# A change to a kernel

A Trainium2 kernel in raw Bass. Each change is traced through the code before it is run; then its result is given, and at the end why.

## The inputs

From the reference program:

~~~python
D_MODEL = 2048
BATCH = 1
SEQ = 256
DEPTH = 1
HEAD_DIM = 128
N_FOX_HEADS = 8
N_MOBA_HEADS = 8
FOX_WIDTH = N_FOX_HEADS * HEAD_DIM
MOBA_WIDTH = N_MOBA_HEADS * HEAD_DIM
MIX_WIDTH = FOX_WIDTH + MOBA_WIDTH
FOX_Q_BLOCK = 128
MOBA_BLOCK = 256
MOBA_TOPK = 3
MOBA_Q_CHUNK = 32
REL_BUCKETS = 32
REL_MAX_DIST = 128
N_GROUPS = 4
EXPERTS_PER_GROUP = 4
N_EXPERTS = N_GROUPS * EXPERTS_PER_GROUP
EXPERT_TOPK = 2
D_EXPERT = 512
EPS = 1e-6
NEG = -1e30
kernel_name = 'hymba_fox_moba_hmoe_layer'
_drawn_inputs = setup_inputs
def setup_inputs(seed: int = 0) -> dict:
    key = jax.random.key(seed)
    ks = jax.random.split(key, 20)
    f32 = jnp.float32
    L = DEPTH
    nrm = jax.random.normal
    x = nrm(ks[0], (BATCH, SEQ, D_MODEL), f32)
    attn_norm_g = 1.0 + 0.02 * nrm(ks[1], (L, D_MODEL), f32)
    w_qkv = nrm(ks[2], (L, D_MODEL, 3 * MIX_WIDTH), f32) * D_MODEL ** -0.5
    w_fg = nrm(ks[3], (L, D_MODEL, N_FOX_HEADS), f32) * (0.1 * D_MODEL ** -0.5)
    w_in = jnp.concatenate([w_qkv, w_fg], axis=-1)
    b_forget = 4.0 + 0.5 * nrm(ks[4], (L, N_FOX_HEADS), f32)
    fox_out_norm_g = 1.0 + 0.02 * nrm(ks[5], (L, FOX_WIDTH), f32)
    moba_out_norm_g = 1.0 + 0.02 * nrm(ks[6], (L, MOBA_WIDTH), f32)
    rel_bias = 0.5 * nrm(ks[7], (N_MOBA_HEADS, REL_BUCKETS), f32)
    w_out = nrm(ks[8], (L, MIX_WIDTH, D_MODEL), f32) * MIX_WIDTH ** -0.5
    ffn_norm_g = 1.0 + 0.02 * nrm(ks[9], (L, D_MODEL), f32)
    w_group_router = nrm(ks[10], (L, D_MODEL, N_GROUPS), f32) * D_MODEL ** -0.5
    b_group_router = 0.01 * nrm(ks[11], (L, N_GROUPS), f32)
    w_expert_router = nrm(ks[12], (L, D_MODEL, N_GROUPS, EXPERTS_PER_GROUP), f32) * D_MODEL ** -0.5
    b_expert_router = 0.01 * nrm(ks[13], (L, N_GROUPS, EXPERTS_PER_GROUP), f32)
    w_gate = nrm(ks[14], (L, N_EXPERTS, D_MODEL, D_EXPERT), f32) * D_MODEL ** -0.5
    w_up = nrm(ks[15], (L, N_EXPERTS, D_MODEL, D_EXPERT), f32) * D_MODEL ** -0.5
    w_down = nrm(ks[16], (L, N_EXPERTS, D_EXPERT, D_MODEL), f32) * D_EXPERT ** -0.5
    final_norm_g = 1.0 + 0.02 * nrm(ks[17], (D_MODEL,), f32)
    return {'x': x, 'attn_norm_g': attn_norm_g, 'w_in': w_in, 'b_forget': b_forget,
            'fox_out_norm_g': fox_out_norm_g, 'moba_out_norm_g': moba_out_norm_g, 'rel_bias': rel_bias,
            'w_out': w_out, 'ffn_norm_g': ffn_norm_g, 'w_group_router': w_group_router,
            'b_group_router': b_group_router, 'w_expert_router': w_expert_router,
            'b_expert_router': b_expert_router, 'w_gate': w_gate, 'w_up': w_up, 'w_down': w_down,
            'final_norm_g': final_norm_g}
def setup_inputs(seed=0):
    import zlib
    import numpy as np
    out = dict(_drawn_inputs(seed))
    spreads = {}
    factors = {'fox_out_norm_g': 11.647,
     'moba_out_norm_g': 11.44,
     'b_group_router': 27.175,
     'b_expert_router': 62.211,
     'final_norm_g': 7.968,
     'ffn_norm_g': 8.0}
    for name, (base, spread) in spreads.items():
        noise = np.random.default_rng([zlib.crc32(name.encode()), seed]).standard_normal(out[name].shape)
        drawn = base * np.exp(spread * noise) if base else spread * noise
        out[name] = jnp.asarray(drawn.astype(out[name].dtype))
    for name, factor in factors.items():
        out[name] = (out[name] * factor).astype(out[name].dtype)
    return out
~~~

## The kernel

This version passes the check below. Parts that the changes do not touch are left out, as marked.

~~~python
from contextlib import ExitStack
import numpy as np
import concourse.bass as bass
from concourse import mybir
ALU = mybir.AluOpType
ACT = mybir.ActivationFunctionType
AX = mybir.AxisListType
F32 = mybir.dt.float32
F32R = mybir.dt.float32r
I32 = mybir.dt.int32
P = 128
T = 256
HALF = T // P
D = 2048
KD = D // P
HD = 128
HEADS = 16
FOX = 8
GROUP_H = 4
HEAD_GROUPS = HEADS // GROUP_H
NE = 16
F = 512
KF = F // P
CAP = 64
PAIRS = NE // 2
# ... lines 26 to 28 left out
NEG = -1e30
BUCKETS = 32
SCALE = HD ** -0.5
# ... lines 32 to 40 stand in the diff
SLOTS_PAIR = 2 * (2 * KD // KPS + KF * D // SLOT)
SLOTS_PASS = PAIRS * SLOTS_PAIR
N_HALVES = 2 * (SLOTS_IN + SLOTS_OUT)
SPLITS = 4
HALF_SLOT = SLOT // 2
assert SLOTS_QKV % RING == 0 and 2 * SLOTS_PAIR % MOE_RING == 0
COLS, C_N = {}, 0
for _name, _n in (("gT", 3 * KD), ("relT", HEADS), ("onehot", 384), ("ident", P), ("tri", P), ("ones", P),
                  ("strict", P), ("window", CAP), ("ramp", 4), ("steps", 4), ("wf", KD * FOX + 24),
                  ("wr", KD * (NG + NE) + 12), ("bf", HALF * FOX), ("rb", HALF * (NG + NE)), ("add4", NG + NE)):
# ... lines 51 to 54 left out
def small_table(i):
# ... lines 56 to 70 left out
    put("gT", gains.reshape(3 * KD, P).T)
    put("wf", i["w_in"][0, :, 3 * D:].reshape(KD, P, FOX).transpose(1, 0, 2))
    routers = np.concatenate([i["w_group_router"][0], i["w_expert_router"][0].reshape(D, NE)], 1)
    put("wr", routers.reshape(KD, P, NG + NE).transpose(1, 0, 2))
# ... lines 75 to 91 left out
def layer(nc, x_in, xT_in, small_in, w_in, w_out, w_gate, w_up, w_down, g_final, out):
    ctx = ExitStack()
    with ctx:
        def sem(name):
            return ctx.enter_context(nc.semaphore(name))
# ... lines 97 to 109 left out
        extra = sb("extra", [P, 4, SLOT])
        gfin = sb("gfin", [P, D])
        sg = sb("sg", [P, F])
        hid = sb("hid", [P, F])
        hidT = sb("hidT", [P, KF, P])
        pickD = sb("pickD", [P, HALF, 2 * CAP])
        pickW = sb("pickW", [P, HALF, 2 * CAP])
        y_sum = sb("y_sum", [P, HALF, D])
        early_a = sb("early_a", [P, 4, SLOT])
# ... lines 119 to 126 left out
        early_b = sb("early_b", [P, 2, SLOT])
        ring = sb("ring", [P, RING, SLOT])
# ... lines 129 to 134 left out
        xeT = heads[:, :].rearrange("p (k s) -> p k s", k=KD)
# ... lines 136 to 138 left out
        y_slots = rows[:, :]
        small = sb("small", [P, C_N])
        def of(name, rows_=P):
# ... lines 142 to 144 left out
        window, ramp, gT = of("window"), of("ramp"), of("gT")
# ... lines 146 to 151 left out
        pickWT = sb("pickWT", [P, T])
# ... lines 153 to 173 left out
        bank = [ctx.enter_context(nc.psum_tensor(f"bank{i}", [P, 512], F32)) for i in range(8)]
        xT_in_s = [sem(f"xT_loaded{c}") for c in range(4)]
        x_loaded, gfin_loaded = sem("x_loaded"), sem("gfin_loaded")
        first_half_in = sem("first_half_in")
        parts_ready = sem("parts_ready")
        parts_moved = sem("parts_moved")
        first_loaded, small_loaded = sem("first_loaded"), sem("small_loaded")
        slot_in = [sem(f"slot_in{s}") for s in range(RING)]
# ... lines 182 to 187 stand in the diff
        band_stored, c_stored, bias_loaded = sem("band_stored"), sem("c_stored"), sem("bias_loaded")
        bias_ready = sem("bias_ready")
        squares = sem("squares")
# ... lines 191 to 205 left out
        routed_pe, pass_ready = sem("routed_pe"), sem("pass_ready")
        y_begun = sem("y_begun")
        pickD_ready, pickW_ready = sem("pickD_ready"), sem("pickW_ready")
# ... lines 209 to 215 stand in the diff
        out_ready, out_stored = sem("out_ready"), sem("out_stored")
        window_ready = sem("window_ready")
        dve_step, act_step = sem("dve_step"), sem("act_step")
# ... lines 219 to 224 left out
        gT_cols = COLS["gT"].start
        OUT_ORDER = [(kind, cb, 2 * kind + j) for kind in range(2) for cb in range(4) for j in range(2)]
        GATHER_BANKS = (6, 7, 4, 5)
        LAST_BANKS = (0, 1, 6, 7)
# ... lines 229 to 240 stand in the diff
            def __init__(self, eng, own):
                self.eng, self.own, self.n = eng, own, 0
            def __call__(self, ins):
# ... lines 244 to 246 left out
        def half_block(n):
            s, part = divmod(n, 2)
            return s, s % RING, slice(part * HALF_SLOT, (part + 1) * HALF_SLOT)
        @block.sync
        def _(sp):
            def qkv_load(hg, s, first):
                b, j = divmod(s, KD // KPS)
                kind, half = divmod(hg, 2) if first else (hg // 2, hg % 2)
                col = kind * 3072 + half * 512 + b * 1024
                if not first or s >= RING:
                    sp.wait_ge(halves_split, 2 * (hg * SLOTS_QKV + s - RING + 1))
                sp.dma_start(ring[:, s % RING, :].rearrange("p (k n) -> p k n", k=KPS),
                             w_in_v[:, j, :, bass.ds(col, 512)]).then_inc(slot_in[s % RING], 16)
            sp.dma_start(small[:, 0:FIRST_COLS], small_in[:, 0:FIRST_COLS]).then_inc(first_loaded, 16)
            def xT_load(c):
                sp.dma_start(xT[:, 4 * c:4 * c + 4, :], xT_in[:, 4 * c:4 * c + 4, :]).then_inc(xT_in_s[c], 16)
            xT_load(0)
            for part, landed in enumerate((first_half_in, slot_in[0])):
                sp.dma_start(ring[:, 0, part * HALF_SLOT:(part + 1) * HALF_SLOT].rearrange("p (k n) -> p k n", k=2),
                             w_in_v[:, 0, 2 * part:2 * part + 2, 0:512]).then_inc(landed, 16)
# ... lines 267 to 271 left out
            sp.dma_start(small[:, FIRST_COLS:], small_in[:, FIRST_COLS:]).then_inc(small_loaded, 16)
            for s in range(3, SLOTS_QKV):
                qkv_load(0, s, True)
                if s == 4:
                    for h in range(HALF):
                        sp.dma_start(x[:, h, :], x_in[0, h * P:(h + 1) * P, :]).then_inc(x_loaded, 16)
# ... lines 278 to 294 stand in the diff
                sp.dma_start(ring[:, n % RING, :].rearrange("p (k n) -> p k n", k=KPS),
                             w_out_v[:, j, :, cb * 512:(cb + 1) * 512]).then_inc(slot_in[n % RING], 16)
# ... lines 297 to 317 stand in the diff
            sp.wait_ge(pass_ready, 1)
            passes = sp.value_load(n_pass[0:1, 0:1], min_val=1, max_val=T // CAP)
            with sp.If(passes > 1):
                with sp.Fori(1, passes) as p:
                    with sp.Fori(0, PAIRS // 2) as body:
                        body_loads(body, p * SLOTS_PASS + body * (2 * SLOTS_PAIR))
            for n in range(4):
                h, cols = n // 2, slice(n % 2 * (D // 2), (n % 2 + 1) * (D // 2))
                sp.wait_ge(out_ready, n + 1)
                sp.dma_start(out[0, h * P:(h + 1) * P, cols], x[:, h, cols]).then_inc(out_stored, 16)
            sp.wait_ge(out_stored, 16 * 4)
        @block.scalar
        def _(act):
            own = Own(act, act_step)
            for s in (exps_ready, gate_read, y_moved_act, t_moved):
                act.sem_inc(s, FREE)
# ... lines 334 to 336 left out
            def high(h, n):
# ... lines 338 to 341 left out
                else:
                    act.wait_ge(slot_in[at], 16 * (SLOTS_QKV // RING * h + s // RING + 1))
                if not (isinstance(h, int) and done < SPLITS):
                    act.wait_ge(halves_used, done - SPLITS + 1)
                nc.scalar.activation(w_hi[:, n % SPLITS, :], ring[:, at, cols], ACT.Copy).then_inc(halves_hi, 1)
            act.wait_ge(first_loaded, 16)
            for k in range(KD):
                if k % 4 == 0:
                    act.wait_ge(xT_in_s[k // 4], 16)
                nc.scalar.activation(hT_hi[:, k, :], xT[:, k, :], ACT.Copy,
                                     scale=gT[:, k:k + 1]).then_inc(hT_hi_ready, 1)
# ... lines 353 to 355 left out
            def attend(h, s):
                g = h - 1
                def turned(a):
                    act.wait_ge(t_full, FREE + 4 * g + a + 1)
                    act.wait_ge(pv_full, FREE + 4 * g + a)
                    nc.scalar.activation(prT[:, :], bank[7][:, 0:3 * P], ACT.Copy).then_inc(t_moved, 1)
                def exps(a):
                    act.wait_ge(nmx_ready, 4 * g + a + 1)
                    act.wait_ge(t_full, FREE + 4 * g + a)
# ... lines 365 to 368 left out
                def outputs(a):
                    n = 4 * g + a
                    act.wait_ge(pv_full, FREE + n + 1)
                    act.wait_ge(sq_added, 1 + n)
                    src = bank[4 + a % 2][:, 0:T]
                    nc.scalar.activation(oT_hi[:, bass.ds(n, 1), :].rearrange("p o t -> p (o t)"), src, ACT.Copy,
                                         scale=small[:, bass.ds(gT_cols + KD + n, 1)])
                    nc.scalar.activation(sq[:, :], src, ACT.Square).then_inc(o_hi_ready, 1)
# ... lines 377 to 382 left out
            def period(h, s, attending):
# ... lines 384 to 387 left out
                if s == SLOTS_QKV - 1:
                    act.wait_ge(halves_used, 2 * SLOTS_QKV * h + 2 * s + 2)
                    if attending:
                        act.wait_ge(pv_full, FREE + 4 * h)
# ... lines 392 to 408 left out
            with act.Fori(1, HEAD_GROUPS) as h:
# ... lines 410 to 418 left out
            def new_xT(cb):
                act.wait_ge(xt_full, 2 * cb + 1)
                nc.scalar.activation(newT[:, 4 * cb:4 * cb + 2, :], tokens_of(bank[XT_BANK[cb]][:, :]),
                                     ACT.Copy).then_inc(xt_moved_act, 1)
            for i in range(SLOTS_OUT):
                if i in (12, 14):
                    new_xT(i // 2 - 6)
                if 2 * i + 4 < 2 * SLOTS_OUT:
# ... lines 427 to 429 left out
                if 2 * i + 5 < 2 * SLOTS_OUT:
# ... lines 431 to 438 left out
            new_x(3)
            new_xT(3)
            root(4)
# ... lines 442 to 470 stand in the diff
                                     accum_out=ssq[:, 12 + n:13 + n]).then_inc(squares, 1)
                if n == 5:
                    root(5, slice(0, 1))
            root(6, slice(1, 2))
        @block.gpsimd
        def _(pool):
# ... lines 477 to 480 left out
            for w, n, gains in ((wf, FOX, gT[:, 0:KD]), (wr, NG + NE, gT[:, 2 * KD:3 * KD])):
                by_block = w[:, 0:KD * n].rearrange("p (k n) -> p k n", k=KD)
                nc.gpsimd.tensor_tensor(by_block, by_block, gains.unsqueeze(2).to_broadcast([P, KD, n]),
                                        ALU.mult).then_inc(wsmall_ready, 1)
# ... lines 485 to 494 left out
            def group_bias(g):
                pool.wait_ge(bias_loaded, 32 * (g + 1))
                if g:
                    pool.wait_ge(s_moved, FREE + 4 * g)
# ... lines 499 to 508 left out
            for n in range(HEADS):
                pool.wait_ge(o_hi_ready, n + 1)
                pool.wait_ge(sq_added, 1 + n)
                dst = sqs[:, n // FOX, :]
# ... lines 513 to 526 stand in the diff
                    beside()
                dve.wait_ge(ms_ready, k)
                dve.wait_ge(sd_ready, k + (k > 4))
                guess, error = r0[:, cols], r1[:, cols]
                own(nc.vector.reciprocal(guess, sd[:, cols]))
                own(nc.vector.tensor_tensor(error, guess, guess, ALU.mult))
                own(nc.vector.tensor_tensor(error, error, ms[:, cols], ALU.mult))
                own(nc.vector.tensor_scalar(error, error, -0.5, 1.5, ALU.mult, ALU.add))
                own(nc.vector.tensor_tensor(rs[:, k - 1 if row is None else row, cols], guess, error, ALU.mult))
            def low(h, n):
# ... lines 537 to 539 left out
                ins = nc.vector.tensor_tensor(w_lo[:, n % SPLITS, :], ring[:, at, cols],
                                              w_hi[:, n % SPLITS, :].bitcast(F32), ALU.subtract)
                ins.then_inc(halves_split, 1)
            dve.wait_ge(small_pe, 1)
            nc.vector.tensor_copy(band, bank[7][0:HEADS, 0:384]).then_inc(small_dve, 1)
            for k in range(KD):
                dve.wait_ge(hT_hi_ready, k + 1)
                nc.vector.scalar_tensor_tensor(out=hT_lo[:, k, :], in0=xT[:, k, :], scalar=gT[:, k:k + 1],
                                               in1=hT_hi[:, k, :].bitcast(F32), op0=ALU.mult,
# ... lines 549 to 552 left out
            def attend(h, s, part):
                g = h - 1
                def scores(a):
# ... lines 556 to 558 left out
                    dve.wait_ge(exps_ready, FREE + 4 * g + a)
# ... lines 560 to 564 left out
                    dve.wait_ge(s_moved, FREE + 4 * g + a + 1)
# ... lines 566 to 568 left out
                def probs(a):
                    dve.wait_ge(exps_ready, FREE + 4 * g + a + 1)
                    nc.vector.reciprocal(rinv[:, :], rsum[:, :]).then_inc(pr_ready, 1)
                    dve.wait_ge(pr_ready, FREE + 2 * (4 * g + a) + 1)
# ... lines 573 to 589 left out
            def by_head(h, s, dst, first_bank, scale, moved):
                dve.wait_ge(halves_used, 2 * SLOTS_QKV * h + 2 * s)
                for n in range(2):
                    nc.vector.tensor_tensor(dst[:, 2 * n:2 * n + 2, :], tokens_of(bank[first_bank + n][:, :]),
                                            scale[:, :].unsqueeze(1).to_broadcast([P, 2, T]),
                                            ALU.mult).then_inc(moved, 1)
# ... lines 596 to 649 left out
            def add_out(kind, cb):
                i = OUT_ORDER.index((kind, cb, 2 * kind + 1))
                dve.wait_ge(halves_used, 2 * (SLOTS_IN + i + 1))
# ... lines 653 to 662 left out
            for i in range(SLOTS_OUT):
# ... lines 664 to 675 left out
                if i in (1, 8):
                    dve.wait_ge(sums_full, 1 + i // 8)
                    rsqrt(2 + i // 8, bank[5 if i == 1 else 7][:, 256:258], D // 2)
                    dve.sem_inc(sums_read, 1)
# ... lines 680 to 701 left out
            best1, best2, first = rt[:, :, 40:44], rt[:, :, 44:48], rt[:, :, 48:52]
# ... lines 703 to 709 left out
            dve.wait_ge(parts_ready, 1)
            nc.vector.tensor_copy(hid[:, 0:T], bank[4][:, 0:T]).then_inc(parts_moved, 1)
# ... lines 712 to 721 left out
            step(TT(hot1, hit, per_group(first), ALU.is_equal), TT(g_hot, g_hit, per_half(g_first), ALU.is_equal))
            for h in range(HALF):
                last = nc.vector.scalar_tensor_tensor(
                    out=rt[:, h, 100:116], in0=rt[:, h, 68:84], scalar=NEG, in1=rt[:, h, 4:20], op0=ALU.mult,
# ... lines 726 to 729 left out
            step(TT(hit, hit, ramp44, ALU.mult))
            step(TR(first, hit, AX.X, ALU.max))
            step(TT(hot2, hit, per_group(first), ALU.is_equal))
            step(TT(hot1, hot1, hot2, ALU.add))
            TT(wide_mask, hot1, per_group(g_hot), ALU.mult).then_inc(small_dve, 1)
# ... lines 735 to 739 left out
            step(TT(exp_e, exp_e, per_group(e_sum), ALU.mult))
            step(TT(exp_e, exp_e, hot1, ALU.mult))
# ... lines 742 to 744 left out
            own(nc.vector.scalar_tensor_tensor(out=pos[:, :, 0:NE], in0=ranks, scalar=1.0, in1=mask[:, :, :],
                                               op0=ALU.add, op1=ALU.mult))
# ... lines 747 to 750 left out
            def pick(dst, pair, ready):
                for half in range(HALF):
                    for e in range(2):
                        n = 2 * pair + e
                        n = slice(n, n + 1) if isinstance(n, int) else bass.ds(n, 1)
                        weight = rs[:, 3, half:half + 1] if dst is pickD else comb[:, half, n]
                        last = nc.vector.tensor_scalar(dst[:, half, e * CAP:(e + 1) * CAP], window, pos[:, half, n],
                                                       weight, ALU.is_equal, ALU.mult)
                last.then_inc(ready, 1)
            pick(pickD, 0, pickD_ready)
            step(TR(e_sum, exp_e, AX.X, ALU.add))
            step(nc.vector.reciprocal(e_sum, e_sum))
            step(TT(e_sum, e_sum, g_hot, ALU.mult))
            step(TT(e_sum, e_sum, per_half(g_sum), ALU.mult))
            step(TT(weight, exp_e, per_group(e_sum), ALU.mult),
                 nc.vector.tensor_scalar(pos[:, :, NE:], pos[:, :, 0:2], -float(CAP), None, ALU.add))
# ... lines 767 to 806 stand in the diff
                dve.wait_ge(squares, HALF + 8 + 4 * (h + 1))
                own(nc.vector.tensor_reduce(ssq[:, 20 + h:21 + h], ssq[:, 12 + 4 * h:16 + 4 * h], AX.X, ALU.add))
            def finish(h, part):
                cols = slice(part * (D // 2), (part + 1) * (D // 2))
                nc.vector.scalar_tensor_tensor(out=x[:, h, cols], in0=y_sum[:, h, cols], scalar=rs[:, 4, h:h + 1],
                                               in1=gfin[:, cols], op0=ALU.mult, op1=ALU.mult).then_inc(out_ready, 1)
# ... lines 813 to 817 left out
            dve.wait_ge(gfin_loaded, 16)
# ... lines 819 to 821 left out
            finish(1, 0)
            finish(1, 1)
        @block.tensor
# ... lines 825 to 830 stand in the diff
                nc.tensor.matmul(dst, hi, rhs_of(rhs[1]), start=False, stop=False)
                return nc.tensor.matmul(dst, lo, rhs_of(rhs[0]), start=False, stop=last)
            def half_product(h, n, lhs, dst, k0, k_first, k_last):
                pe.wait_ge(halves_split, 2 * SLOTS_QKV * h + n + 1)
                for half in range(HALF):
                    for kk in range(2):
                        last = split_product(bank[dst + half][:, :], lhs, (w_hi, w_lo), k0 + kk,
# ... lines 838 to 840 left out
                last.then_inc(halves_used, 1)
            def narrow_product(dst, tokens, w, n, ks, first, last):
                for k in ks:
                    quad = slice(k % 4 * QUAD, (k % 4 + 1) * QUAD)
                    ins = nc.tensor.matmul(dst[quad, 0:T], w[:, k * n:k * n + QUAD], tokens[:, k, :],
                                           start=k < first + 4, stop=k > last - 4)
                return ins
            def add_quarters(dst, parts, n):
                for half in range(HALF):
                    ins = nc.tensor.matmul(dst[:, half * QUAD:half * QUAD + n], parts[:, half * P:(half + 1) * P],
# ... lines 851 to 855 left out
            def attend(h, s):
                g = h - 1
                def scores(a):
# ... lines 859 to 861 left out
                    pe.wait_ge(s_moved, FREE + 4 * g + a)
                    for qt in range(HALF):
                        dst = bank[6][:, 0:P] if qt == 0 else bank[6][:, P:3 * P]
                        n = (qt + 1) * P
                        last = nc.tensor.matmul(dst, qT[:, a, qt * P:n], kT[:, a, 0:n], start=True, stop=True)
                    last.then_inc(s_full, 1)
                def values(a):
                    pe.wait_ge(t_moved, FREE + 4 * g + a + 1)
                    pe.wait_ge(v_moved, 2 * h)
                    if a >= 2:
                        pe.wait_ge(o_moved, FREE + 4 * g + a - 1)
                    dst, v = bank[4 + a % 2], v_tok[:, :, a * HD:(a + 1) * HD]
                    nc.tensor.matmul(dst[:, 0:T], v[:, 0], prT[:, 0:T], start=True, stop=False)
                    nc.tensor.matmul(dst[:, P:T], v[:, 1], prT[:, T:T + P], start=False,
                                     stop=True).then_inc(pv_full, 1)
                def turn(a):
                    pe.wait_ge(pr_ready, FREE + 2 * (4 * g + a) + 2)
                    pe.wait_ge(t_moved, FREE + 4 * g + a)
# ... lines 880 to 888 left out
            def turned_product(h, n, dst, k0):
                pe.wait_ge(halves_split, 2 * SLOTS_QKV * h + n + 1)
                for kk in range(2):
                    k = k0 + kk
                    for a in range(GROUP_H):
                        to = bank[dst + a // 2][:, a % 2 * T:(a % 2 + 1) * T]
# ... lines 895 to 900 left out
                last.then_inc(halves_used, 1)
            def period(h, s, attending):
                b, j = divmod(s, KD // KPS)
                if attending and j == 0:
                    pe.wait_ge((q_moved, k_moved, v_moved)[b], 2 * h)
                    if b == 2:
                        pe.wait_ge(o_moved, FREE + 4 * h)
# ... lines 908 to 916 left out
            for s in range(SLOTS_QKV):
# ... lines 918 to 920 left out
                if s == 3:
                    pe.wait_ge(small_loaded, 16)
                    pe.wait_ge(wsmall_ready, 1)
                    narrow_product(bank[6], xT, wf, FOX, range(KD), 0, KD - 1).then_inc(small_pe, 1)
# ... lines 925 to 957 left out
            def route(cb):
# ... lines 959 to 961 left out
                return narrow_product(bank[4], newT, wr, NG + NE, range(4 * cb, 4 * cb + 4), 0, KD - 1)
            for i, (kind, cb, j) in enumerate(OUT_ORDER):
                dst = OUT_BANKS[kind, cb]
                if j == 2 * kind:
# ... lines 966 to 968 left out
                    elif (kind, cb) in ((0, 2), (0, 3)):
                        pe.wait_ge(fox_added, 2 * cb - 2)
                    elif (kind, cb) in ((1, 2), (1, 3)):
                        pe.wait_ge(fox_added, 2 * cb + 2)
                    if (kind, cb) == (1, 0):
                        pe.wait_ge(o_moved, FREE + HEADS)
                    if (kind, cb) == (1, 1):
                        pe.wait_ge(sums_read, 2)
                for part in range(2):
                    half_product(HEAD_GROUPS, 2 * i + part, (oT_hi, oT_lo), dst, KPS * j + 2 * part, 8 * kind,
# ... lines 979 to 996 left out
            route(3).then_inc(parts_ready, 1)
            pe.wait_ge(parts_moved, 1)
            add_quarters(bank[5], hid, NG + NE).then_inc(routed_pe, 1)
            pe.wait_ge(small_dve, 7)
            masks = mask[:, :, :].rearrange("p h e -> p (h e)")
            nc.tensor.matmul(bank[1][:, 0:2 * NE], strict, masks, start=True, stop=False, skip_group_check=True)
            nc.tensor.matmul(bank[1][:, NE:3 * NE], ones, masks, start=False, stop=False, skip_group_check=True)
            nc.tensor.matmul(bank[1][:, 2 * NE:3 * NE], ones, mask[:, 0, :], start=False, stop=True,
# ... lines 1005 to 1016 stand in the diff
                    if c == 2:
                        pe.wait_ge(y_moved_dve, FREE + 2 * q)
                    for k in range(4):
                        for half in range(HALF):
                            kd = 4 * c + k
                            last = nc.tensor.matmul(bank[GATHER_BANKS[c]][:, k * P:(k + 1) * P],
                                                    x[:, half, kd * P:(kd + 1) * P], pickD[:, half, :],
                                                    start=(half == 0), stop=(half == HALF - 1))
                    last.then_inc(g_full, 1)
                gather(0)
                for m in range(2):
                    for j in range(KD // KPS):
                        if m == 0 and j < 3:
                            gather(j + 1)
                        if m == 0:
                            pe.wait_ge(g_moved, 4 * q + j + 1)
                        if j == 0:
                            pe.wait_ge((gate_read, hid_ready)[m], FREE + q)
                        at = 2 * (m * (KD // KPS) + j)
                        s = [landed(at + e) for e in range(2)]
                        for k in range(KPS):
                            kd = KPS * j + k
                            for e in range(2):
                                last = nc.tensor.matmul(bank[m][e * CAP:(e + 1) * CAP, :],
                                                        xeT[:, kd, e * CAP:(e + 1) * CAP],
                                                        s[e][:, k * 512:(k + 1) * 512],
# ... lines 1043 to 1058 stand in the diff
                        last.then_inc(wt_full, 1)
                pe.wait_ge(hid_ready, FREE + q + 1)
                for k in range(KF):
                    last = nc.tensor.transpose(bank[6][:, k * P:(k + 1) * P], hid[:, k * P:(k + 1) * P], ident)
                last.then_inc(hidT_full, 1)
                pe.wait_ge(hidT_moved, q + 1)
                pe.wait_ge(wt_moved, q + 1)
                for k in range(KF):
                    s = [landed(2 * (2 * KD // KPS + k) + e) for e in range(2)]
                    for cb in range(4):
                        for e in range(2):
                            last = nc.tensor.matmul(bank[2 + cb][e * CAP:(e + 1) * CAP, :],
                                                    hidT[:, k, e * CAP:(e + 1) * CAP],
                                                    s[e][:, cb * 512:(cb + 1) * 512],
# ... lines 1073 to 1089 stand in the diff
    import concourse.bacc as bacc
    from concourse.bass_utils import run_bass_kernel_spmd
    nc = bacc.Bacc("TRN2", target_bir_lowering=False, num_devices=1)
    i = {n: np.asarray(a) for n, a in inputs.items()}
    arrays = {
        "x": i["x"],
        "xT": i["x"][0].T.reshape(KD, P, T).transpose(1, 0, 2),
        "small": small_table(i),
        "w_in": i["w_in"], "w_out": i["w_out"], "w_gate": i["w_gate"], "w_up": i["w_up"], "w_down": i["w_down"],
        "g_final": i["final_norm_g"],
# ... lines 1100 to 1107 left out
~~~

## The check

Each version is built for the chip and then run in the instruction-level simulator with its race detector on. The run must end, and the outputs must be finite and agree with the reference within bounds. A version can fail by a data race, a semaphore race, a deadlock, NaN or inf, wrong values, a read of memory that it has not written, or a refusal by the build. The simulator fills memory that was never written with NaN and refuses most reads of bytes that still belong to an earlier tile.

## Change 1, to the kernel above

~~~diff
--- before.py
+++ after.py
@@ -32,9 +32,11 @@
 SLOT = 2048
 RING = 6
 MOE_RING = 16
+ONCE = 4
 EARLY = 6
 KPS = SLOT // 512
 FREE = 1
+SCATTERS = 8
 SLOTS_QKV = 3 * KD // KPS
 SLOTS_IN = HEAD_GROUPS * SLOTS_QKV
 SLOTS_OUT = (D // 512) * KD // KPS
@@ -182,6 +184,7 @@
         halves_hi, halves_split = sem("halves_hi"), sem("halves_split")
         halves_used = sem("halves_used")
         moe_in = [sem(f"moe_in{s}") for s in range(MOE_RING)]
+        once_in = [sem(f"once_in{s}") for s in range(ONCE)]
         moe_used = sem("moe_used")
         hT_hi_ready, hT_ready = sem("hT_hi_ready"), sem("hT_ready")
         wsmall_ready = sem("wsmall_ready")
@@ -209,7 +212,6 @@
         g_full, g_moved = sem("g_full"), sem("g_moved")
         hidT_full, hidT_moved = sem("hidT_full"), sem("hidT_moved")
         scat_full, scat_moved = sem("scat_full"), sem("scat_moved")
-        y_zero = sem("y_zero")
         wt_full, wt_moved = sem("wt_full"), sem("wt_moved")
         gate_read, hid_ready = sem("gate_read"), sem("hid_ready")
         y_moved_act, y_moved_dve = sem("y_moved_act"), sem("y_moved_dve")
@@ -229,12 +231,18 @@
         LAST_ORDER = (0, 2, 1, 3)
         XT_BANK = {0: 4, 1: 6, 2: 6, 3: 0}
         OUT_BANKS = {(0, 0): 0, (0, 1): 2, (0, 2): 0, (0, 3): 2, (1, 0): 4, (1, 1): 6, (1, 2): 0, (1, 3): 2}
-        def moe_slot(j):
-            s = j % MOE_RING
+        def moe_slot(j, first=False):
+            if first and MOE_RING <= j < MOE_RING + ONCE:
+                s = j - MOE_RING
+                return (y_sum[:, 0, :], y_sum[:, 1, :], gfin[:, :], y_slots)[s], once_in[s], 0
+            turn, s = divmod(j if first and j < MOE_RING else j - ONCE, MOE_RING)
             if s < EARLY:
-                return early_a[:, s, :] if s < 4 else early_b[:, s - 4, :]
-            s -= EARLY
-            return ring[:, (SLOTS_IN + SLOTS_OUT + s) % RING, :] if s < RING else extra[:, s - RING, :]
+                to = early_a[:, s, :] if s < 4 else early_b[:, s - 4, :]
+            elif s < EARLY + RING:
+                to = ring[:, (SLOTS_IN + SLOTS_OUT + s - EARLY) % RING, :]
+            else:
+                to = extra[:, s - EARLY - RING, :]
+            return to, moe_in[s], turn
         def tokens_of(cols):
             return cols.rearrange("p (k t) -> p k t", k=2)
         class Own:
@@ -278,17 +286,17 @@
             with sp.Fori(1, HEAD_GROUPS) as hg:
                 for s in range(SLOTS_QKV):
                     qkv_load(hg, s, False)
-            def moe_load(j, pair, j_in_pair):
+            def moe_load(j, pair, j_in_pair, first=False):
                 c, e = divmod(j_in_pair, 2)
                 n = KD // KPS
                 w, c = ((w_gate_v, c), (w_up_v, c - n), (w_down_v, c - 2 * n))[min(c // n, 2)]
                 src = w[:, bass.ds(2 * pair + e, 1), c]
-                dst = moe_slot(j)
+                dst, landed, _ = moe_slot(j, first)
                 if w is w_down_v:
                     src = src.rearrange("p o d -> p (o d)")
                 else:
                     dst, src = dst.rearrange("p (k f) -> p k f", k=KPS), src.rearrange("p o k f -> p (o k) f")
-                sp.dma_start(dst, src).then_inc(moe_in[j % MOE_RING], 16)
+                sp.dma_start(dst, src).then_inc(landed, 16)
             for i, (_, cb, j) in enumerate(OUT_ORDER):
                 n = SLOTS_IN + i
                 sp.wait_ge(halves_split, 2 * (n - RING + 1))
@@ -297,21 +305,25 @@
                 if i == 7:
                     sp.wait_ge(halves_used, 2 * SLOTS_IN)
                 if i in (7, 9):
-                    moe_load(i - 7, 0, i - 7)
-                    moe_load(i - 6, 0, i - 6)
+                    moe_load(i - 7, 0, i - 7, True)
+                    moe_load(i - 6, 0, i - 6, True)
                 if i == 12:
                     sp.wait_ge(pv_full, FREE + HEADS)
-                    moe_load(4, 0, 4)
-                    moe_load(5, 0, 5)
+                    moe_load(4, 0, 4, True)
+                    moe_load(5, 0, 5, True)
             def body_loads(body, base, first=False):
                 for j in range(EARLY if first else 0, 2 * SLOTS_PAIR):
-                    if not first or j >= MOE_RING:
+                    if first and j < EARLY + RING:
+                        sp.wait_ge(halves_split, 2 * (SLOTS_IN + SLOTS_OUT - RING + 1 + j - EARLY))
+                    elif first and j < MOE_RING + ONCE:
+                        sp.wait_ge(halves_used, N_HALVES)
+                        if j == MOE_RING + ONCE - 1:
+                            sp.wait_ge(parts_ready, 1)
+                    elif first and j < 2 * MOE_RING + ONCE:
+                        sp.wait_ge(moe_used, j - ONCE - MOE_RING + 1)
+                    else:
                         sp.wait_ge(moe_used, base + (j - MOE_RING + 1))
-                    elif j < EARLY + RING:
-                        sp.wait_ge(halves_split, 2 * (SLOTS_IN + SLOTS_OUT - RING + 1 + j - EARLY))
-                    else:
-                        sp.wait_ge(halves_used, N_HALVES)
-                    moe_load(j, 2 * body + j // SLOTS_PAIR, j % SLOTS_PAIR)
+                    moe_load(j, 2 * body + j // SLOTS_PAIR, j % SLOTS_PAIR, first)
             body_loads(0, 0, True)
             with sp.Fori(1, PAIRS // 2) as body:
                 body_loads(body, body * (2 * SLOTS_PAIR))
@@ -442,29 +454,31 @@
             act.wait_ge(small_dve, 8)
             nc.scalar.activation(less[:, :, :], less[:, :, :], ACT.Exp).then_inc(small_act, 1)
             act.wait_ge(pass_ready, 1)
-            act.dma_start(gfin[:, :], g_final.partition_broadcast(P)).then_inc(gfin_loaded, 16)
-            for h in range(HALF):
-                nc.scalar.activation(y_sum[:, h, :], x[:, h, :], ACT.Copy).then_inc(y_begun, 1)
             passes = act.value_load(n_pass[0:1, 0:1], min_val=1, max_val=T // CAP)
-            with act.Fori(0, passes) as p:
-                with act.Fori(0, PAIRS) as i:
-                    q = p * PAIRS + i
-                    base = q * SLOTS_PAIR
-                    act.wait_ge(moe_used, base + 8)
-                    act.wait_ge(hid_ready, FREE + q)
-                    nc.scalar.activation(sg[:, :], bank[0][:, :], ACT.Silu).then_inc(gate_read, 1)
-                    act.wait_ge(hidT_full, q + 1)
-                    nc.scalar.activation(hidT[:, :, :].rearrange("p k s -> p (k s)"), bank[6][:, :],
-                                         ACT.Copy).then_inc(hidT_moved, 1)
-                    act.wait_ge(moe_used, base + SLOTS_PAIR)
-                    for cb in range(2):
-                        nc.scalar.activation(y_slots[:, cb * 512:(cb + 1) * 512], bank[2 + cb][:, :],
-                                             ACT.Copy).then_inc(y_moved_act, 1)
+            def pair(q, first=False):
+                base = q * SLOTS_PAIR
+                act.wait_ge(moe_used, base + 8)
+                act.wait_ge(hid_ready, FREE + q)
+                nc.scalar.activation(sg[:, :], bank[0][:, :], ACT.Silu).then_inc(gate_read, 1)
+                act.wait_ge(hidT_full, q + 1)
+                nc.scalar.activation(hidT[:, :, :].rearrange("p k s -> p (k s)"), bank[6][:, :],
+                                     ACT.Copy).then_inc(hidT_moved, 1)
+                if first:
+                    act.dma_start(gfin[:, :], g_final.partition_broadcast(P)).then_inc(gfin_loaded, 16)
+                    for h in range(HALF):
+                        nc.scalar.activation(y_sum[:, h, :], x[:, h, :], ACT.Copy).then_inc(y_begun, 1)
+                act.wait_ge(moe_used, base + SLOTS_PAIR)
+                for cb in range(2):
+                    nc.scalar.activation(y_slots[:, cb * 512:(cb + 1) * 512], bank[2 + cb][:, :],
+                                         ACT.Copy).then_inc(y_moved_act, 1)
+            pair(0, True)
+            with act.Fori(1, passes * PAIRS) as q:
+                pair(q)
             nc.scalar.activation(sd[:, :], ms[:, :], ACT.Sqrt).then_inc(sd_ready, 1)
             for n in range(8):
                 h, cb = divmod(n, 4)
                 cb = LAST_ORDER[cb]
-                act.wait_ge(scat_moved, passes * (8 * PAIRS) + n + 1)
+                act.wait_ge(scat_moved, passes * (SCATTERS * PAIRS) + n + 1)
                 if n >= 2:
                     act.wait_ge(squares, HALF + 8 + n - 1)
                 nc.scalar.activation((sg, hid)[n % 2][:, :], y_sum[:, h, cb * 512:(cb + 1) * 512], ACT.Square,
@@ -513,14 +527,12 @@
                 nc.gpsimd.tensor_tensor(dst, dst, sq[:, :], ALU.add).then_inc(sq_added, 1)
                 if n % GROUP_H == GROUP_H - 1 and n < HEADS - 1:
                     group_bias(n // GROUP_H + 1)
-            nc.gpsimd.memset(pickWT[:, :], 0.0)
-            pool.wait_ge(parts_ready, 1)
-            nc.gpsimd.memset(y_slots, 0.0).then_inc(y_zero, 1)
         @block.vector
         def _(dve):
             own = Own(dve, dve_step)
             for s in (s_moved, y_moved_dve, hid_ready, pr_ready, o_moved):
                 dve.sem_inc(s, FREE)
+            dve.sem_inc(scat_moved, SCATTERS)
             def rsqrt(k, sums, width, row=None, cols=slice(0, 2), beside=None):
                 nc.vector.tensor_scalar(ms[:, cols], sums, 1.0 / width, EPS, ALU.mult, ALU.add).then_inc(ms_ready, 1)
                 if beside:
@@ -767,40 +779,49 @@
             step(nc.vector.tensor_copy(comb[:, :, NE:], comb[:, :, 0:2]))
             dve.wait_ge(pass_ready, 1)
             passes = dve.value_load(n_pass[0:1, 0:1], min_val=1, max_val=T // CAP)
-            with dve.Fori(0, passes) as p:
-                with dve.Fori(0, PAIRS) as i:
-                    q = p * PAIRS + i
-                    base = q * SLOTS_PAIR
-                    for c in range(4):
-                        dve.wait_ge(g_full, 4 * q + c + 1)
-                        nc.vector.tensor_tensor(
-                            xeT[:, 4 * c:4 * c + 4, :],
-                            bank[GATHER_BANKS[c]][:, :].rearrange("p (k s) -> p k s", k=4),
-                            gT[:, 2 * KD + 4 * c:2 * KD + 4 * c + 4].unsqueeze(2).to_broadcast([P, 4, P]),
-                            ALU.mult).then_inc(g_moved, 1)
-                    dve.wait_ge(wt_full, FREE + q)
-                    pick(pickW, i, pickW_ready)
+            def pair(q, i, first=False):
+                base = q * SLOTS_PAIR
+                for c in range(4):
+                    dve.wait_ge(g_full, 4 * q + c + 1)
+                    nc.vector.tensor_tensor(
+                        xeT[:, 4 * c:4 * c + 4, :],
+                        bank[GATHER_BANKS[c]][:, :].rearrange("p (k s) -> p k s", k=4),
+                        gT[:, 2 * KD + 4 * c:2 * KD + 4 * c + 4].unsqueeze(2).to_broadcast([P, 4, P]),
+                        ALU.mult).then_inc(g_moved, 1)
+                dve.wait_ge(wt_full, FREE + q)
+                pick(pickW, i, pickW_ready)
+                if not first:
                     dve.wait_ge(y_begun, HALF)
                     for n in range(8):
                         cb, h = divmod(n, HALF)
-                        dve.wait_ge(scat_full, 8 * q + n + 1)
+                        dve.wait_ge(scat_full, SCATTERS * q + n + 1)
                         part = y_sum[:, h, cb * 512:(cb + 1) * 512]
                         nc.vector.tensor_tensor(part, part, bank[7 - n % 2][:, :], ALU.add).then_inc(scat_moved, 1)
-                    dve.wait_ge(wt_full, FREE + q + 1)
-                    nc.vector.tensor_copy(pickWT[:, :], bank[2][:, 0:T]).then_inc(wt_moved, 1)
-                    dve.wait_ge(gate_read, FREE + q + 1)
-                    dve.wait_ge(moe_used, base + 16)
-                    nc.vector.tensor_tensor(hid[:, :], sg[:, :], bank[1][:, :], ALU.mult).then_inc(hid_ready, 1)
-                    pick(pickD, i + 1, pickD_ready)
-                    dve.wait_ge(moe_used, base + SLOTS_PAIR)
-                    for cb in range(2, 4):
-                        nc.vector.tensor_copy(y_slots[:, cb * 512:(cb + 1) * 512],
-                                              bank[2 + cb][:, :]).then_inc(y_moved_dve, 1)
+                dve.wait_ge(wt_full, FREE + q + 1)
+                nc.vector.tensor_copy(pickWT[:, :], bank[2][:, 0:T]).then_inc(wt_moved, 1)
+                dve.wait_ge(gate_read, FREE + q + 1)
+                dve.wait_ge(moe_used, base + 16)
+                nc.vector.tensor_tensor(hid[:, :], sg[:, :], bank[1][:, :], ALU.mult).then_inc(hid_ready, 1)
+                pick(pickD, i + 1, pickD_ready)
+                dve.wait_ge(moe_used, base + SLOTS_PAIR)
+                for cb in range(2, 4):
+                    nc.vector.tensor_copy(y_slots[:, cb * 512:(cb + 1) * 512],
+                                          bank[2 + cb][:, :]).then_inc(y_moved_dve, 1)
+            def next_window(p):
                 nc.vector.tensor_scalar(window, window, float(CAP), None, ALU.add).then_inc(window_ready, 1)
                 dve.wait_ge(window_ready, p + 1)
+            pair(0, 0, True)
+            with dve.Fori(1, PAIRS) as i:
+                pair(i, i)
+            next_window(0)
+            with dve.If(passes > 1):
+                with dve.Fori(1, passes) as p:
+                    with dve.Fori(0, PAIRS) as i:
+                        pair(p * PAIRS + i, i)
+                    next_window(p)
             def add_last(n):
                 h, cb = n // 4, LAST_ORDER[n % 4]
-                dve.wait_ge(scat_full, passes * (8 * PAIRS) + n + 1)
+                dve.wait_ge(scat_full, passes * (SCATTERS * PAIRS) + n + 1)
                 part = y_sum[:, h, cb * 512:(cb + 1) * 512]
                 nc.vector.tensor_tensor(part, part, bank[LAST_BANKS[n % 4]][:, :], ALU.add).then_inc(scat_moved, 1)
             def total(h):
@@ -825,6 +846,7 @@
         def _(pe):
             for s in (pv_full, wt_full, t_full):
                 pe.sem_inc(s, FREE)
+            pe.sem_inc(scat_full, SCATTERS)
             def split_product(dst, lhs, rhs, k, cols, rhs_of, first, last):
                 hi, lo = lhs[0][:, k, cols], lhs[1][:, k, cols]
                 nc.tensor.matmul(dst, hi, rhs_of(rhs[0]), start=first, stop=False)
@@ -1005,12 +1027,12 @@
                              skip_group_check=True).then_inc(routed_pe, 1)
             pe.wait_ge(pass_ready, 1)
             passes = pe.value_load(n_pass[0:1, 0:1], min_val=1, max_val=T // CAP)
-            def pair(body, u):
+            def pair(body, u, first=False):
                 q = body * 2 + u
                 def landed(j):
-                    j += u * SLOTS_PAIR
-                    pe.wait_ge(moe_in[j % MOE_RING], 16 * (j // MOE_RING + 1) + body * (16 * 2 * SLOTS_PAIR // MOE_RING))
-                    return moe_slot(j)
+                    to, loaded, turn = moe_slot(u * SLOTS_PAIR + j, first)
+                    pe.wait_ge(loaded, 16 * (turn + 1) + body * (16 * 2 * SLOTS_PAIR // MOE_RING))
+                    return to
                 def gather(c):
                     if c == 0:
                         pe.wait_ge(pickD_ready, q + 1)
@@ -1043,16 +1065,16 @@
                                                         start=(kd == 0), stop=(kd == KD - 1))
                                 if k == KPS - 1:
                                     last.then_inc(moe_used, 1)
-                    if m == 0:
-                        pe.wait_ge(y_zero, 1)
+                    if m == 0 and not (first and u == 0):
                         pe.wait_ge(y_moved_act, FREE + 2 * q)
                         for n in range(8):
                             cb, half = divmod(n, HALF)
                             if n >= 2:
-                                pe.wait_ge(scat_moved, 8 * q + n - 1)
+                                pe.wait_ge(scat_moved, SCATTERS * q + n - 1)
                             nc.tensor.matmul(bank[7 - n % 2][:, :], pickWT[:, half * P:(half + 1) * P],
                                              y_slots[:, cb * 512:(cb + 1) * 512], start=True,
                                              stop=True).then_inc(scat_full, 1)
+                    if m == 0:
                         pe.wait_ge(pickW_ready, q + 1)
                         for half in range(HALF):
                             last = nc.tensor.transpose(bank[2][:, half * P:(half + 1) * P], pickW[:, half, :], ident)
@@ -1073,17 +1095,18 @@
                                                     start=(k == 0), stop=(k == KF - 1))
                             if cb == 3:
                                 last.then_inc(moe_used, 1)
-            with pe.Fori(0, passes) as p:
-                with pe.Fori(0, PAIRS // 2) as body:
-                    for u in range(2):
-                        pair(p * (PAIRS // 2) + body, u)
+            for u in range(2):
+                pair(0, u, True)
+            with pe.Fori(1, passes * (PAIRS // 2)) as body:
+                for u in range(2):
+                    pair(body, u)
             pairs = passes * PAIRS
             for n in range(8):
                 half, cb = n // 4, LAST_ORDER[n % 4]
                 if n < 4:
                     pe.wait_ge((y_moved_act, y_moved_dve)[cb // 2], FREE + 2 * pairs - 1 + cb % 2)
                 else:
-                    pe.wait_ge(scat_moved, 8 * pairs + n - 3)
+                    pe.wait_ge(scat_moved, SCATTERS * pairs + n - 3)
                 nc.tensor.matmul(bank[LAST_BANKS[n % 4]][:, :], pickWT[:, half * P:(half + 1) * P],
                                  y_slots[:, cb * 512:(cb + 1) * 512], start=True, stop=True).then_inc(scat_full, 1)
 def kernel(**inputs):
~~~

### Trace

1. The hunks, in order.
   - Constants: ONCE = 4 and SCATTERS = 8.
   - Semaphores: four `once_in` are added and `y_zero` is removed.
   - `moe_slot` returns (buffer, semaphore, turn). First-body loads 16 to 19 go to `y_sum[:, 0]`, `y_sum[:, 1]`, `gfin` and `y_slots`. Later loads use `j - ONCE` in the 16-slot ring.
   - SP: `moe_load` and `body_loads` get new waits on `halves_split`, `halves_used`, `parts_ready` and `moe_used`.
   - ACT: pair 0 is peeled. The `gfin` DMA and the two `y_sum` copies move into it, after `hidT_moved`. The loop becomes `Fori(1, passes * PAIRS)`.
   - Pool: the memsets of `pickWT` and `y_slots` are removed.
   - DVE: `scat_moved` is preset to 8, pair 0 is peeled without the adds into `y_sum`, and an `If` covers the later passes.
   - PE: `scat_full` is preset to 8, `landed` uses the tuple, pair 0 issues no scatter, and body 0 is peeled.

2. Slot arithmetic. KPS = 2048 // 512 = 4 and KD // KPS = 4. SLOTS_PAIR = 2 * (8 + 4) = 24, so a body is 48 loads. In the first body, loads 0 to 15 have turn 0, slots 0 to 15. Loads 16 to 19 go to the once buffers. Load 20 gives divmod(16, 16) = (1, 0), load 35 gives (1, 15), load 36 gives (2, 0) and load 47 gives (2, 11). Slots 0 to 11 are thus filled three times and slots 12 to 15 twice.
   In body 1, load 0 gives divmod(-4, 16) = (-1, 12). The PE wait is 16 * 0 + 48 = 48, the third fill of slot 12. Load 4 gives (0, 0), wait 16 + 48 = 64, the fourth fill of slot 0. Load 47 gives (2, 11), wait 48 + 48 = 96, the sixth fill. The counts agree.

3. Does SP overwrite a ring slot that is still being read? Load 20 waits `moe_used >= 20 - 4 - 16 + 1` = 1, the use of load 0. Load 35 waits 16, the use of load 15. Load 36 falls to the else branch: 0 + 36 - 16 + 1 = 21, the use of load 20. Body 1 load 0 waits 48 - 15 = 33, the use of load 32, which was in slot 12. `moe_used` rises once per slot in load order: at `k == KPS - 1` for each e, and at `cb == 3` for each e. Every reuse of the ring waits for the right use.

4. Which PE reads use the once buffers? The down product calls `landed(2 * (2 * KD // KPS + k) + e)` = 16 + 2k + e. For u = 0, k = 0 takes loads 16 and 17, that is `y_sum[:, 0]` and `y_sum[:, 1]`. k = 1 takes loads 18 and 19, that is `gfin` and `y_slots`. Load shapes: a w_down slot is [P, 2048], and each of `y_sum[:, h, :]` and `gfin` has 2048 columns. The declaration of `rows` behind `y_slots` is left out; the scatter reads 4 * 512 columns of it. PE waits `once_in` to 16 * (0 + 1) + 0 = 16 before each.

5. Does the new place of the `y_sum` and `gfin` initialisation wait for those reads? In pair 0, ACT runs:
   `act.wait_ge(hidT_full, q + 1)`
   the copy to `hidT`, incrementing `hidT_moved`
   `act.dma_start(gfin[:, :], g_final.partition_broadcast(P))`
   `activation(y_sum[:, h, :], x[:, h, :], ACT.Copy)` for h = 0 and 1
   and only then `act.wait_ge(moe_used, base + SLOTS_PAIR)`.
   PE runs `pe.wait_ge(hidT_moved, q + 1)`, `pe.wait_ge(wt_moved, q + 1)`, and then the down matmuls that read `y_sum` and `gfin` as weights. So the increment that releases the reads is issued by ACT just before its overwrites. The last waits that ACT passed are `moe_used >= 8`, `hid_ready >= 1` and `hidT_full >= 1`.
   `hidT_full` follows `hid_ready >= 2`, which DVE raises after `moe_used >= 16`. At that point the gate and up slots, loads 0 to 15, have been used. Loads 16 to 19 need `moe_used` 17 to 20, which ACT does not await before it writes. The `moe_used >= 24` wait would cover them, but it stands below the copies.

6. Could some other path order the copies? ACT does not wait on `once_in`. SP's loads 16 to 18 wait only on `halves_used >= N_HALVES`, so SP's DMA into `y_sum[:, 0]` may still be writing when ACT writes there. PE's own `once_in` wait comes after `hidT_moved`, so it is not behind anything ACT has seen. `hidT_full` is attached to the transpose of `hid`, ahead of PE's waits on loads 16 onward. The Trainium skill's overview page states that engines run in parallel and synchronise only through semaphores, so being next in ACT's stream orders nothing against PE.
   Two conflicts are therefore open. One is ACT's write of `y_sum[:, h]` against PE's down-matmul reads and against the SP load. The other is ACT's `gfin` DMA against SP's DMA of load 18 and PE's read of it. The skill's DMA page also says that nothing orders DMAs across engines except a completion semaphore, and none is waited on here.

7. `y_slots`, load 19. Its next writers are ACT's and DVE's copies after `moe_used >= 24`, which covers use 20. The load itself waits on `parts_ready`, the same condition the removed Pool memset had. Earlier readers of `rows` are in omitted lines. This buffer closes as far as the lines show.

8. Scatter counts without pair 0. Presets make both `scat_full` and `scat_moved` 8. At q = 1, DVE waits `scat_full >= 8 + n + 1`, and PE waits `scat_moved >= 8 + n - 1` for n >= 2, so n = 2 needs 9, the first add. At the end DVE waits `8 * pairs + n + 1`: 8 preset plus 8 * (pairs - 1) scatters gives 8 * pairs before the last eight. PE and ACT agree.

9. The removed memsets. `pickWT` is first written at pair 0 by `tensor_copy(pickWT[:, :], bank[2][:, 0:T])`. Its first reader is now the q = 1 scatter, which follows `wt_moved >= 1` on PE. `y_slots` is filled by pair 0's copies: `y_moved_act >= 3` stands before the scatter and `y_moved_dve >= 3` before gather 2. No unwritten read appears.

10. Loop ends. DVE calls `next_window(0)`, which waits for 1, then p + 1 for later passes inside the `If`. PE's `Fori(1, passes * 4)` covers bodies 1 onward, and ACT's `Fori(1, passes * 8)` covers pairs 1 onward. For one pass that is, with the peeled body 0 and pair 0, 4 bodies and 8 pairs. No wait is left unmet.

11. Weighing. The counts, ring reuse and scatter presets hold. The fault of steps 5 and 6 is present on every run: pair 0 overwrites `y_sum` and `gfin` while they serve as weight slots for its down product, and no wait lies between. Damaged weights could also give wrong values, but the race detector meets the unordered accesses first. The forecast is a data race in SBUF on `gfin` or `y_sum`.

Verdict before the run: it fails with a data race (chance of passing: 3 in 100).

### Result

The version failed with a data race.

~~~text
RaceCondition: Single-core race (core 0)
WRITE(gfin) without proper synchronization with prior op WRITE(gfin) that updates once_in2 to 16, but this WRITE only waited on once_in2 >= 0. Both are SDMA packets (numbered per (queue, engine) ring, over the whole run, in the order their producers registered them): prior is packets on HWDGE queue of SP (qSPDynamicHW) engines 0,1,2,3,4,5,6,7,8,9,10,11,12,13,14,15 (#91 on engine 0); current is packets on HWDGE queue of Activation (qActDynamicHW) engines 0,1,2,3,4,5,6,7,8,9,10,11,12,13,14,15 (#0 on engine 0): different DMA queues, and nothing but a waited semaphore orders packets across queues. [cut]
Prior Instruction I-279 :  SP DMACopy wait:S[halves_used]>=128 out=[dt.float32@gfin_set:[[2048, 128], [1, 2048]]] in=[dt.float32@in_w_down_set+262144:[[2048, 128], [1, 2048]]] queue=qSPDynamicHW mode=Copy oob_is_err=True cce_op=AluOpType.bypass single_packet=False ant_dge_precooked=True  update:S[once_in2]+=16
Current Instruction I-1483 : ACT DMACopy out=[dt.float32@gfin_set:[[2048, 128], [1, 2048]]] in=[dt.float32@in_g_final_set:[[0, 128], [1, 2048]]] queue=qActDynamicHW mode=Copy oob_is_err=True cce_op=AluOpType.bypass single_packet=False ant_dge_precooked=True  update:S[gfin_loaded]+=16
~~~

## Trying a fix

Steps 5 and 6 found this fault. The prior write is I-279, SP's load 18 into `gfin` (`once_in2` to 16); the current one is ACT's DMA I-1483. The message is cut. The block belongs below `moe_used >= base + SLOTS_PAIR`, which also covers the `y_sum` copies.

~~~diff
--- before.py
+++ after.py
@@ -464,12 +464,12 @@
                 nc.scalar.activation(hidT[:, :, :].rearrange("p k s -> p (k s)"), bank[6][:, :],
                                      ACT.Copy).then_inc(hidT_moved, 1)
+                act.wait_ge(moe_used, base + SLOTS_PAIR)
+                for cb in range(2):
+                    nc.scalar.activation(y_slots[:, cb * 512:(cb + 1) * 512], bank[2 + cb][:, :],
+                                         ACT.Copy).then_inc(y_moved_act, 1)
                 if first:
                     act.dma_start(gfin[:, :], g_final.partition_broadcast(P)).then_inc(gfin_loaded, 16)
                     for h in range(HALF):
                         nc.scalar.activation(y_sum[:, h, :], x[:, h, :], ACT.Copy).then_inc(y_begun, 1)
-                act.wait_ge(moe_used, base + SLOTS_PAIR)
-                for cb in range(2):
-                    nc.scalar.activation(y_slots[:, cb * 512:(cb + 1) * 512], bank[2 + cb][:, :],
-                                         ACT.Copy).then_inc(y_moved_act, 1)
             pair(0, True)
             with act.Fori(1, passes * PAIRS) as q:
~~~

PE reaches `moe_used` 24 only after it has waited for loads 16 to 18 and used them, so both writes and reads precede ACT's overwrites. No deadlock follows: DVE first needs `y_begun` in pair 1, and pair 0 needs nothing from the moved block. Counts are unchanged. The remaining risk is a second fault hidden behind this one, perhaps in left-out users of `rows` or `y_sum`; it is smaller than the odds of a clean run. Chance of passing: 85 in 100.

The patched version passed the check.

The clean run confirms that no second fault which the check can see lay behind the first; the patched version was not run on a chip. The patch cures the fault. It gives up the overlap of the `gfin` DMA and the `y_sum` copies with pair 0's down product. A wait for `moe_used` at 20, the use of load 19, placed above the block would also have served and kept part of that overlap.

## Why change 1 failed

The deciding rule is that being next in ACT's stream orders nothing against PE's reads or SP's DMAs. The Trainium skill's overview page has engines synchronise only through semaphores, and its DMA page orders two DMAs only by a completion semaphore that is waited on.

Before the change neither buffer was a weight slot, so no weight-slot load or down-product matmul stood against their initialisation. A chip would likely be harmed: ACT's copies start beside the matmuls that `hidT_moved` releases (not run).

The trace in hindsight. The forecast was right. Steps 5 and 6 decided it: ACT's last waits reach only `moe_used` 16, through `hidT_full` and PE's wait for `hid_ready` at 2, while loads 16 to 19 need 17 to 20. One line of step 1 is false: `moe_load` gets no wait, and the `halves_split` and `halves_used` waits of `body_loads` stood there before, the second now reaching loads 16 to 19 as well. Recounted: `N_HALVES` is 2 * (48 + 16) = 128, and body 1 load 0 waits 33 and fills slot 12. The run of the patched version bears out the scatter presets, the removed memsets and the loop ends for the checker, for the number of passes that the inputs give; no printed line shows whether the `If` for later passes was entered. Steps 4 and 7 leaned on left-out lines for `rows` behind `y_slots`; the patched version's pass settles them in the simulator.

To carry over. When a buffer is lent as an extra load slot before its own initialisation, check that a wait orders the initialising write, directly or through another engine's waits, after the last use of the lent load, and that this wait stands above the write rather than below it.
